# A change to a kernel

A Trainium2 kernel in raw Bass. Each change is traced through the code before it is run; then its result is given, and at the end why.

## The inputs

From the reference program:

~~~python
D_MODEL = 1024
BATCH = 1
SEQ = 256
DEPTH = 2
RET_HEADS = 4
RET_QK_DIM = 128
RET_V_DIM = 256
RET_CHUNK = 128
SB_HEADS = 8
SB_HEAD_DIM = 128
SB_BLOCK = 128
D_FF = 4 * D_MODEL
ROPE_BASE = 10000.0
NORM_EPS = 1e-6
GN_EPS = 1e-5
RET_QK = RET_HEADS * RET_QK_DIM
RET_V = RET_HEADS * RET_V_DIM
SB_W = SB_HEADS * SB_HEAD_DIM
IN_SIZES = (RET_QK, RET_QK, RET_V, RET_V, SB_W, SB_W, SB_W, D_MODEL, D_MODEL)
D_IN = RET_QK * 2 + RET_V * 2 + SB_W * 3 + D_MODEL * 2
DEPTH_2 = 1
D_MIX = D_MODEL
POOL_WINDOWS = (2, 4, 8, 16)
POOL_GROUPS = len(POOL_WINDOWS)
POOL_CH = 64
POOL_WIDTH = POOL_GROUPS * POOL_CH
MAX_WIN = max(POOL_WINDOWS)
HGRN_WIDTH = D_MIX - POOL_WIDTH
HGRN_HEAD_DIM = 128
HGRN_HEADS = HGRN_WIDTH // HGRN_HEAD_DIM
CHUNK = 64
D_FF_2 = 4 * D_MODEL
RMS_EPS = 1e-5
IN_WIDTH = POOL_WIDTH + 4 * HGRN_WIDTH
_drawn_inputs = setup_inputs
def setup_inputs(seed=0):
    out = dict(first_inputs(seed))
    for name, value in second_inputs(seed + 1).items():
        if name != "x":
            out[name + "_2"] = value
    return out
def setup_inputs(seed=0):
    import zlib
    import numpy as np
    out = dict(_drawn_inputs(seed))
    spreads = {}
    factors = {'hgrn_norm_g_2': 2.67}
    for name, (base, spread) in spreads.items():
        noise = np.random.default_rng([zlib.crc32(name.encode()), seed]).standard_normal(out[name].shape)
        drawn = base * np.exp(spread * noise) if base else spread * noise
        out[name] = __import__('jax').numpy.asarray(drawn.astype(out[name].dtype))
    for name, factor in factors.items():
        out[name] = (out[name] * factor).astype(out[name].dtype)
    return out
~~~

## The kernel

This version passes the check below. Parts that the changes do not touch are left out, as marked.

~~~python
import math
from contextlib import ExitStack
import numpy as np
import concourse.bass as bass
from concourse import mybir
F32 = mybir.dt.float32
F32R = mybir.dt.float32r
U32 = mybir.dt.uint32
U8 = mybir.dt.uint8
ALU = mybir.AluOpType
ACT = mybir.ActivationFunctionType
X_AXIS = mybir.AxisListType.X
P = 128
D = 1024
T = 256
TILES = T // P
KT = D // P
DEPTH = 2
HALF = 512
# ... lines 20 to 30 left out
NORM_EPS, RMS_EPS, GN_EPS = 1e-6, 1e-5, 1e-5
# ... lines 32 to 34 left out
LAYER_PIECES = MIX_PIECES + MLP_PIECES
# ... lines 36 to 39 left out
class Place:
    def __init__(self, fixed, *terms):
        self.fixed = fixed + sum(reg * stride for reg, stride in terms if isinstance(reg, int))
        self.terms = tuple(t for t in terms if not isinstance(t[0], int))
    def __add__(self, n):
        return Place(self.fixed + n, *self.terms)
    def slot(self, n):
        assert all(stride % n == 0 for _, stride in self.terms)
        return self.fixed % n
    def count(self, more=0, per=1):
        v = self.fixed // per + more
        for reg, stride in self.terms:
            v = reg * (stride // per) + v
        return v
# ... lines 54 to 67 left out
    before = (s < t).astype(f)
# ... lines 69 to 81 left out
def build(nc, x, w_in, p_ret, p_sb, w_out, w_up, w_down, g_mix, g_mlp, g_final, norm_mix_g_2, w_in_2, pool_w_2,
# ... lines 83 to 85 left out
    with ctx:
# ... lines 87 to 99 left out
        HALVES = slice(0, PIECE // 2), slice(PIECE // 2, PIECE)
# ... lines 101 to 104 left out
        xs = place("xs", [P, TILES, D], F32)
        hT = place("hT", [P, KT, 2 * T], F32R)
        gain = place("gain", [P, 2, D], F32)
        htok_at = at[0]
        htok = place("htok", [P, TILES, D], F32)
        gain_row_at = htok_at + D * 4
        carry = place("carry", [P, 2, 2, T], F32)
        gain_row = place("gain_row", [P, D], F32, gain_row_at)
        ones_row = place("ones_row", [P, P], F32, gain_row_at + D * 4)
        sumsq = place("sumsq", [P, 4], F32)
        wide_sums = place("wide_sums", [P, 4], F32)
        wide_scale = place("wide_scale", [P, 2], F32)
        row_sumsq = place("row_sumsq", [P, 2], F32)
        row_scale = place("row_scale", [P, 2], F32)
        row_bias = place("row_bias", [P, 2], F32)
        meansq = place("meansq", [P, 2], F32)
        rstd = place("rstd", [P, 2], F32)
        powers = place("powers", [P, 2], F32)
        rms_eps = place("rms_eps", [P, 1], F32)
        norm_eps = place("norm_eps", [P, 2], F32)
        gn_eps = place("gn_eps", [P, 1], F32)
        v_sums = place("v_sums", [P, 2 * TILES], F32)
# ... lines 127 to 142 left out
        sbv = place("sbv", [P, TILES, D], F32)
# ... lines 144 to 164 left out
        squares = place("squares", [P, D], F32, squares_at)
        uT = place("uT", [P, 3, 2, 2 * T], F32R, u_at)
        us = place("us", [P, 2, T], F32, y_at)
        junk = place("junk", [P, 2, HALF], F32, y_at)
        usq = place("usq", [P, 2, T], F32, y_at + 2 * T * 4)
        wide = place("wide", [P, TILES, D], F32, squares_at)
        wide_sq = place("wide_sq", [P, TILES, D], F32, squares_at + TILES * D * 4)
# ... lines 172 to 190 left out
        hv = place("hv", [P, TILES, HG_H * P], F32)
        st = place("st", [P, HG_H * TILES, P], F32)
# ... lines 193 to 196 left out
        LB_LOGIT, LB_EXP, LB, ONE_LESS, HNORM, PSCALE, LB_INV, LB_P = range(8)
        ps = ctx.enter_context(nc.psum_tensor("ps", [P, 8, HALF], F32))
        def sem(name):
            return ctx.enter_context(nc.semaphore(name))
        raw_in = [sem(f"raw_in{i}") for i in range(SLOTS)]
        hi_ready = sem("hi_ready")
        lo_ready = sem("lo_ready")
        piece_used = sem("piece_used")
        pair_act = sem("pair_act")
        pair_free = sem("pair_free")
        consts_in, decay_in, masks_in = sem("consts_in"), sem("decay_in"), sem("masks_in")
        x_in = [sem("x_in0"), sem("x_in1")]
        ident_in, row_in, row_spread, first_half = (sem(n) for n in ("ident_in", "row_in", "row_spread", "first_half"))
        gain_in = [sem("gain_in0"), sem("gain_in1")]
        small_set = sem("small_set")
        x_ready, row_gained = sem("x_ready"), sem("row_gained")
# ... lines 213 to 219 stand in the diff
        out_full = sem("out_full")
        down_full = sem("down_full")
        z_full, z_masked, z_abs, sb_exp, softplus, log_beta, neg_log_rest = (
            sem(n) for n in ("z_full", "z_masked", "z_abs", "sb_exp", "softplus", "log_beta", "neg_log_rest"))
        after_full, log_weight, weight_exp, sb_out, sb_hi, sb_lo = (
            sem(n) for n in ("after_full", "log_weight", "weight_exp", "sb_out", "sb_hi", "sb_lo"))
        ret_summed, square_rounded = sem("ret_summed"), sem("square_rounded")
        rest_rounded, rest_split = sem("rest_rounded"), sem("rest_split")
        turned, rope_cos, rope_sin, rope_done = (sem(n) for n in ("turned", "rope_cos", "rope_sin", "rope_done"))
        v_summed, ret_scores, ret_decayed, ret_out, ret_squared, ret_var = (
            sem(n) for n in ("v_summed", "ret_scores", "ret_decayed", "ret_out", "ret_squared", "ret_var"))
        ret_log, ret_rstd, ret_normed, ret_gated, ret_hi, ret_lo = (
            sem(n) for n in ("ret_log", "ret_rstd", "ret_normed", "ret_gated", "ret_hi", "ret_lo"))
        gate_clamped, gate_exp, gate_soft, gate_max, gate_sig, gate_done = (
            sem(n) for n in ("gate_clamped", "gate_exp", "gate_soft", "gate_max", "gate_sig", "gate_done"))
        branch_a, branch_b, merged, merged_hi, merged_lo = (
            sem(n) for n in ("branch_a", "branch_b", "merged", "merged_hi", "merged_lo"))
        u_squared, u_hi, u_lo = (sem(n) for n in ("u_squared", "u_hi", "u_lo"))
        consts2_in, cols_in, pads_zero, pool_w_zero, pool_w_in = (
            sem(n) for n in ("consts2_in", "cols_in", "pads_zero", "pool_w_zero", "pool_w_in"))
        lb_step, pool_step, pool_full, pool_hi = (
            sem(n) for n in ("lb_step", "pool_step", "pool_full", "pool_hi"))
        f_clamped, f_exp, f_soft, f_sig, f_k, f_done, span_done = (
            sem(n) for n in ("f_clamped", "f_exp", "f_soft", "f_sig", "f_k", "f_done", "span_done"))
        silu_clamped, silu_exp, silu_soft, silu_sig, silu_done, g_scaled = (
            sem(n) for n in ("silu_clamped", "silu_exp", "silu_soft", "silu_sig", "silu_done", "g_scaled"))
        q_ready, k_even, k_odd, pairs_full, placed_dve, placed_act = (
            sem(n) for n in ("q_ready", "k_even", "k_odd", "pairs_full", "placed_dve", "placed_act"))
        o_full, o_copied, o_squared, o_mean, o_log, o_rstd, o_normed, o_gated, o_hi, y_lo = (
            sem(n) for n in ("o_full", "o_copied", "o_squared", "o_mean", "o_log", "o_rstd", "o_normed", "o_gated",
                             "o_hi", "y_lo"))
        out_sent = sem("out_sent")
# ... lines 252 to 305 left out
        def _(sp):
# ... lines 307 to 334 left out
            def x_load(t):
                sp.dma_start(xs[:, t, :], xt[t]).then_inc(x_in[t], 16)
# ... lines 337 to 387 left out
            for k in range(MIX2_PIECES):
# ... lines 389 to 393 left out
                if k == 3:
                    gain_load(Place(6), norm_mlp_g_2[0], (x_ready, 4 * 6))
                if k == 3:
                    sp.wait_ge(x_ready, 4 * 6)
# ... lines 398 to 401 left out
            for t in range(TILES):
                for c in range(2):
                    half = slice(c * HALF, (c + 1) * HALF)
                    sp.wait_ge(h_ready, 8 + 4 * 6 + 2 * t + c + 1)
                    sp.dma_start(ot[t][:, half], htok[:, t, half]).then_inc(out_sent, 16)
            sp.wait_ge(out_sent, 16 * 2 * TILES)
        @block.tensor
        def _(pe):
# ... lines 410 to 441 left out
            def hi_products(piece, use, t):
# ... lines 443 to 445 left out
                tokens = slice(t * P, (t + 1) * P)
# ... lines 447 to 471 left out
            def down_products(piece, slot, t, c, first, last_one):
                hi, lo = split_ready(piece)
                for k in range(2):
                    w = slice(k * D + c * HALF, k * D + (c + 1) * HALF)
# ... lines 476 to 483 left out
            def mlp(n, stage, piece, use):
# ... lines 485 to 497 left out
                for t in range(TILES):
# ... lines 499 to 507 left out
            def out_products(piece, i, t, moving):
                hi, lo = split_ready(piece)
                for k in range(4):
                    w = slice(k * HALF, (k + 1) * HALF)
# ... lines 512 to 514 left out
            def out_piece(piece, i, moving=hT):
                for t in range(TILES):
# ... lines 517 to 534 left out
            for L in range(DEPTH):
                mixer_norm = Place(0, (L, 2))
                turn_tile(mixer_norm, 0, 0)
                turn_tile(mixer_norm, 0, 1)
# ... lines 539 to 594 left out
                for k in range(MIX_PIECES):
# ... lines 596 to 598 left out
                    if kind in ("sbv", "rv"):
                        def products(j, t, half):
                            hi, lo = split_ready(piece + j)
                            row = i % 2 + j
                            for kk in (2 * half, 2 * half + 1):
                                w = slice(kk * HALF, (kk + 1) * HALF)
# ... lines 605 to 619 left out
                        if k == 0:
                            at_start = mixer_norm.count(0) * 4
# ... lines 622 to 632 left out
                            turn_tile(mixer_norm, 1, 0)
                            turn_tile(mixer_norm, 1, 1)
# ... lines 635 to 642 left out
                        elif k > 1:
                            for t in range(TILES):
# ... lines 645 to 685 left out
            def pairs(kind, i):
                if kind == "diag":
                    pe.wait_ge(f_k, 2 * (i + 1))
                    pe.wait_ge(silu_done, i + 1)
                    for j in range(4):
                        h, t = 2 * i + j // 2, j % 2
                        c = slice(t * P, (t + 1) * P)
                        last = mm(ps[:, 4 + i, j * P:(j + 1) * P], hk[:, h, c], hq[:, h, c], True, True)
                elif kind == "level":
# ... lines 695 to 703 left out
                    for j in range(HG_H * TILES):
                        tokens = slice((j % 2) * P, (j % 2 + 1) * P)
# ... lines 706 to 717 left out
            def slot(n):
                for kind, i in PAIR_SLOTS.get(n, ()):
                    if kind == "out":
                        pe.wait_ge(placed_act, CROSS - MASKED + 1)
                        for r in range(DIAGS):
                            for j in range(2):
                                h = 2 * r + j
                                o, c = ps[:, 4 + r, j * T:(j + 1) * T], slice(h * P, (h + 1) * P)
# ... lines 726 to 741 left out
            for k in range(MIX2_PIECES):
                kind, i = mixer2_piece(k)
                piece, use = Place(first + k), Place(use0 + k)
                if kind == "v":
                    hi, lo = split_ready(piece)
                    pe.wait_ge(pair_free, use.count(1))
                    for t in range(TILES):
                        if t == 1:
                            slot(2 * k)
                        for kk in range(KT):
                            w = slice(kk * 256, (kk + 1) * 256)
# ... lines 753 to 767 left out
        def _(act):
            def convert(piece):
                s = piece.slot(SLOTS)
                act.wait_ge(raw_in[s], piece.count(1, SLOTS) * 16)
                for half in HALVES:
                    act.activation(w_hi[:, s, half], raw[:, s, half], ACT.Copy).then_inc(hi_ready, 1)
            def carry_cross(piece, use):
                act.wait_ge(piece_used, piece.count(SLOTS + 1))
                b = 2 * use.slot(2)
                act.activation(carry[:, use.slot(2), :, :], ps[:, b:b + 2, T:2 * T], ACT.Copy).then_inc(pair_act, 1)
            def square_sum(n, m, t, c):
                act.wait_ge(x_ready, n.count(0) * 4 + (2 * t + c + 1))
                half = slice(c * HALF, (c + 1) * HALF)
                if t:
# ... lines 782 to 787 stand in the diff
                               ps[:, token_bank(t, c), :].rearrange("p (k c) -> p k c", c=P),
                               ACT.Copy).then_inc(h_hi, 1)
            def mlp(n, h, stage, piece, use, more):
                for t, c in BY_TILE:
                    turned_hi(h, t, c)
                convert(piece + 2)
                for t in range(TILES):
                    act.wait_ge(x_ready, n.count(1) * 4)
                    act.activation(squares[:, :], xs[:, t, :], ACT.Square, scale=D ** -0.5,
                                   accum_out=row_sumsq[:, t:t + 1]).then_inc(row_sq, 1)
                    if t == 0:
                        act.wait_ge(row_sq, stage.count(0) * 2 + 1)
                carry_cross(piece, use)
                convert(piece + 3)
# ... lines 802 to 806 left out
                    for j in range(2):
                        carry_cross(here + 2 * j, u + j)
                        convert(here + (2 * j + 3))
                        convert(here + (2 * j + 4))
                carry_cross(piece + 27, use + 14)
                convert(piece + 30)
                convert(piece + 31)
                carry_cross(piece + 28, use + 15)
                if more:
                    convert(piece + 32)
            act.preload_act_table_set("natural_log_exp_and_others")
            act.wait_ge(small_set, 6)
            for L in range(DEPTH):
# ... lines 820 to 827 stand in the diff
                    act.wait_ge(raw_in[0], 16)
                    act.activation(w_hi[:, 0, HALVES[1]], raw[:, 0, HALVES[1]], ACT.Copy).then_inc(hi_ready, 1)
                turned_hi(mixer_norm, 0, 0)
# ... lines 831 to 838 stand in the diff
                def stage(name, i):
                    pair, head = Place(i, (L, SB_H // 2)), Place(i, (L, RET_H))
                    if name == "sb_scores":
                        act.wait_ge(z_abs, pair.count(1))
                        act.activation(soft[:, :, :], soft[:, :, :], ACT.Exp).then_inc(sb_exp, 1)
                        act.wait_ge(sb_exp, pair.count(1))
                        act.activation(soft[:, :, :], soft[:, :, :], ACT.Ln, bias=1.0).then_inc(softplus, 1)
                    elif name == "sb_rest":
                        act.wait_ge(neg_log_rest, pair.count(1))
                        act.activation(rest_hi[:, :, :], zs[:, :, :], ACT.Copy).then_inc(rest_rounded, 1)
                    elif name == "sb_after":
                        act.wait_ge(log_weight, pair.count(1))
                        act.activation(wts[:, :, :], logw[:, :, :], ACT.Exp).then_inc(weight_exp, 1)
# ... lines 852 to 863 left out
                    elif name == "ret_out":
                        act.wait_ge(ret_out, head.count(1))
                        act.activation(rsq[:, :, :], ps[:, 5, :].rearrange("p (e t) -> p e t", e=2),
                                       ACT.Square).then_inc(ret_squared, 1)
                    elif name == "ret_var":
                        act.wait_ge(ret_var, head.count(1))
                        act.activation(rrstd[:, :], ps[:, 7, 0:T], ACT.Ln, bias=gn_eps[:, 0:1]).then_inc(ret_log, 1)
                        act.wait_ge(ret_log, head.count(1))
                        act.activation(rrstd[:, :], rrstd[:, :], ACT.Exp, scale=-0.5).then_inc(ret_rstd, 1)
                for k in range(MIX_PIECES):
# ... lines 874 to 876 left out
                    if kind in ("sbv", "rv"):
                        if i % 2 == 1:
# ... lines 879 to 883 left out
                            else:
                                act.sem_inc(pair_act, 1)
# ... lines 886 to 890 left out
                    if kind in ("rg", "ga", "gb") and gate_at(kind, i) or (kind, i) == ("psb", 0):
# ... lines 892 to 896 left out
                        act.activation(o, z, ACT.Exp, scale=-1.0).then_inc(gate_sig, 1)
                    if kind in ("rg", "ga", "gb"):
                        z = gtmp[gate_at(kind, i) % 2][:, :, :]
                        act.wait_ge(gate_clamped, gate.count(1))
                        act.activation(z, z, ACT.Exp, scale=-1.0).then_inc(gate_exp, 1)
                        act.wait_ge(gate_exp, gate.count(1))
                        act.activation(z, z, ACT.Ln, bias=1.0).then_inc(gate_soft, 1)
                    if k == 20 and L == 1:
                        act.wait_ge(lb_step, 1)
                        act.activation(hcol[:, LB_EXP, :], hcol[:, LB_EXP, :], ACT.Exp).then_inc(lb_step, 1)
                    for s in stages(k):
                        stage(*s)
                mlp(Place(1, (L, 2)), Place(1, (L, 2)), Place(0, (L, 1)), Place(MIX_PIECES, (L, LAYER_PIECES)),
                    Place(MIX_USES, (L, LAYER_USES)), True)
            first, use0 = DEPTH * LAYER_PIECES, DEPTH * LAYER_USES
            def wide_square(t, c):
                q = slice(c * HALF, (c + 1) * HALF)
# ... lines 914 to 928 stand in the diff
            for t in range(TILES):
                act.wait_ge(rstd_ready, 2 * 2 + (t + 1))
                act.activation(xs[:, t, :], wide[:, t, :], ACT.Copy, scale=rstd[:, t:t + 1]).then_inc(x_ready, 2)
            def taken(piece, use, o, width=T):
                act.wait_ge(piece_used, piece.count(SLOTS + 1))
                b = 2 * use.slot(2)
                act.activation(o, ps[:, b:b + 2, 0:width], ACT.Copy).then_inc(pair_act, 1)
            def forget(i):
                z, e = hz[:, 2 * i:2 * i + 2, :], he[:, 2 * i:2 * i + 2, :]
                act.wait_ge(f_clamped, i + 1)
                act.activation(e, z, ACT.Exp, scale=-1.0).then_inc(f_exp, 1)
                act.wait_ge(f_exp, i + 1)
                act.activation(z, e, ACT.Ln, bias=1.0).then_inc(f_soft, 1)
                act.wait_ge(f_soft, i + 1)
                act.activation(z, z, ACT.Exp, scale=-1.0).then_inc(f_sig, 1)
            def forget_bound(i):
                act.wait_ge(f_k, 2 * (i + 1))
                for h in (2 * i, 2 * i + 1):
                    act.activation(hz[:, h, :], hz[:, h, :], ACT.Identity, scale=hcol[:, ONE_LESS, h:h + 1],
                                   bias=hcol[:, LB, h:h + 1]).then_inc(f_done, 1)
            def silu(n):
                act.wait_ge(silu_clamped, n + 1)
                act.activation(htmp[:, :, :], htmp[:, :, :], ACT.Exp, scale=-1.0).then_inc(silu_exp, 1)
                act.wait_ge(silu_exp, n + 1)
                act.activation(htmp[:, :, :], htmp[:, :, :], ACT.Ln, bias=1.0).then_inc(silu_soft, 1)
                act.wait_ge(silu_soft, n + 1)
                act.activation(htmp[:, :, :], htmp[:, :, :], ACT.Exp, scale=-1.0).then_inc(silu_sig, 1)
            def gate_scale(i):
                act.wait_ge(silu_done, DIAGS + i + 1)
                for h in (2 * i, 2 * i + 1):
                    act.activation(hg[:, h, :], hg[:, h, :], ACT.Copy, scale=hcol[:, HNORM, h:h + 1]).then_inc(g_scaled, 1)
# ... lines 960 to 972 left out
            def put(n):
# ... lines 974 to 982 left out
                for b in range(CHUNK // m):
                    s = slice(2 * m * b, 2 * m * b + m)
                    last = act.activation(st[s, :, 2 * m * b + m:2 * m * (b + 1)], o[s, :, m * b:m * (b + 1)], ACT.Copy)
                last.then_inc(placed_act, 1)
            def scale_rows(r):
                act.wait_ge(o_mean, r + 1)
                v = o_scale[:, 2 * r:2 * r + 2, :]
                act.activation(v, ps[:, 4 + r, :].rearrange("p (h t) -> p h t", h=2), ACT.Ln, scale=T / P,
                               bias=rms_eps[:, 0:1]).then_inc(o_log, 1)
                act.wait_ge(o_log, r + 1)
                act.activation(v, v, ACT.Exp, scale=-0.5).then_inc(o_rstd, 1)
# ... lines 994 to 996 left out
            for k in range(MIX2_PIECES):
                kind, i = mixer2_piece(k)
                piece, use = Place(first + k), Place(use0 + k)
                h2 = slice(2 * i, 2 * i + 2)
# ... lines 1001 to 1008 left out
                if k == 11:
                    for r in range(DIAGS):
                        act.wait_ge(o_full, r + 1)
                        o = ps[:, 4 + r, :].rearrange("p (h t) -> p h t", h=2)
                        act.activation(o_square[:, 2 * r:2 * r + 2, :], o, ACT.Square).then_inc(o_squared, 1)
# ... lines 1014 to 1035 left out
                if k == 11:
                    act.wait_ge(pool_full, 1)
                    act.wait_ge(cols_in, 64)
                    for b in range(2):
                        act.activation(yT[:, b, 0:T], ps[:, 7, b * T:(b + 1) * T], ACT.Copy,
                                       scale=hcol[:, PSCALE, b:b + 1]).then_inc(pool_hi, 1)
                    for r in range(DIAGS):
                        scale_rows(r)
                    round_rows(0)
                if kind in ("q", "g"):
                    silu(i + (DIAGS if kind == "g" else 0))
                    if kind == "g":
                        gate_scale(i)
                if kind == "q":
                    carry_keys(i)
                if k == 7:
                    carry_keys(3)
                if k == 8:
                    carry_keys(5)
                if k == 12:
                    round_rows(1)
                    round_rows(2)
# ... lines 1058 to 1076 stand in the diff
                    pool.wait_ge(row_sq, stage.count(0) * 2 + (t + 1))
                    pool.tensor_tensor(row_sumsq[:, c], row_sumsq[:, c], eps, ALU.add).then_inc(row_mean, 1)
                    pool.wait_ge(row_mean, stage.count(0) * 2 + (t + 1))
                    pool.tensor_tensor(row_scale[:, c], row_sumsq[:, c], powers[:, 1:2], ALU.pow).then_inc(row_ready, 1)
            pool.memset(pool_w[:, :, :], 0.0).then_inc(pool_w_zero, 1)
            pool.memset(powers[:, 0:1], -0.5).then_inc(small_set, 1)
            pool.memset(powers[:, 1:2], -1.0).then_inc(small_set, 1)
            pool.memset(rms_eps[:, :], RMS_EPS).then_inc(small_set, 1)
            pool.memset(gn_eps[:, :], GN_EPS).then_inc(small_set, 1)
            pool.memset(norm_eps[:, 0:1], NORM_EPS).then_inc(small_set, 1)
            pool.memset(norm_eps[:, 1:2], RMS_EPS).then_inc(small_set, 1)
            pool.memset(ones_row[0:1, :], 1.0).then_inc(small_set, 1)
            pool.wait_ge(small_set, 7)
            pool.sem_inc(piece_used, SLOTS)
            pool.sem_inc(pair_free, 2)
# ... lines 1092 to 1099 stand in the diff
                        lbs = [hcol[:, r, :] for r in (LB_LOGIT, LB_EXP, LB, ONE_LESS)]
                        pool.wait_ge(cols_in, 64)
                        pool.tensor_tensor(lbs[1], lbs[0], lbs[0], ALU.subtract).then_inc(lb_step, 1)
                        pool.wait_ge(lb_step, 3)
                        pool.tensor_tensor(hcol[:, LB_P, :], lbs[1], hcol[:, LB_INV, :], ALU.mult).then_inc(lb_step, 1)
                        pool.wait_ge(lb_step, 4)
                        pool.tensor_tensor(lbs[2], hcol[:, LB_P, :], hcol[:, LB_P, :], ALU.subtract).then_inc(lb_step, 1)
                        pool.wait_ge(lb_step, 5)
                        pool.tensor_scalar(lbs[3], lbs[2], -1.0, 1.0, ALU.mult, ALU.add).then_inc(lb_step, 1)
                    done = gate_at(kind, i) - 1 if kind in GATES else -1
                    if 0 <= done < RET_H:
                        pool.wait_ge(gate_sig, Place(done, (L, 12)).count(1))
                        g = gr[:, 2 * done:2 * done + 2, :]
                        pool.tensor_tensor(g, g, gtmp[done % 2][:, :, :], ALU.mult).then_inc(gate_done, 1)
                    for name, i in stages(k):
                        pair = Place(i, (L, SB_H // 2))
                        if name == "ret_out":
                            head = Place(i, (L, RET_H))
                            pool.wait_ge(ret_squared, head.count(1))
                            pool.tensor_tensor(rsq[:, 0, :], rsq[:, 0, :], rsq[:, 1, :], ALU.add).then_inc(ret_summed, 1)
                        elif name == "rotate":
                            pool.wait_ge(turned, Place(i, (L, 2)).count(1))
                            pool.wait_ge(consts_in, 16)
                            v = retqkv[:, :, i, :]
                            pool.tensor_tensor(v, v, rope_c[:, 0:1, :].to_broadcast([P, RET_H, T]),
                                               ALU.mult).then_inc(rope_cos, 1)
                mlp(Place(0, (L, 1)), norm_eps[:, 0:1])
            first = DEPTH * LAYER_PIECES
            for t in range(TILES):
                c = slice(t, t + 1)
                pool.wait_ge(sq_ready, 8 + 2 * (t + 1))
# ... lines 1131 to 1147 stand in the diff
                s = piece.slot(SLOTS)
                for n in halves:
                    half = HALVES[n]
                    dve.wait_ge(hi_ready, piece.count(0) * 2 + (n + 1))
                    last = dve.tensor_tensor(w_lo[:, s, half], raw[:, s, half], w_hi[:, s, half].bitcast(F32),
                                             ALU.subtract)
                if n:
                    last.then_inc(lo_ready, 1)
            def split_lo(o, hi, value):
                return dve.tensor_tensor(o, value, hi.bitcast(F32), ALU.subtract)
            def add_cross(use, o):
                dve.wait_ge(pair_act, use.count(1))
                b = 2 * use.slot(2)
                dve.tensor_tensor(o, ps[:, b:b + 2, 0:T], carry[:, use.slot(2), :, :], ALU.add).then_inc(pair_free, 1)
            def quarter(t, c):
                return slice(c * HALF, (c + 1) * HALF)
            def gained(n, h, m, t, c):
                q = quarter(t, c)
                dve.wait_ge(x_ready, n.count(0) * 4 + (2 * t + c + 1))
                dve.wait_ge(gain_in[h.slot(2)], h.count(1, 2) * 16)
                dve.tensor_tensor(htok[:, t, q], xs[:, t, q], gain[:, h.slot(2), q], ALU.mult).then_inc(row_gained, 1)
            def norm_rows(m, t):
                dve.wait_ge(rstd_ready, m.count(0) * 2 + (t + 1))
                for c in range(2):
                    q = quarter(t, c)
                    dve.wait_ge(row_gained, m.count(0) * 4 + (2 * t + c + 1))
                    dve.tensor_scalar(htok[:, t, q], htok[:, t, q], rstd[:, t:t + 1], None, ALU.mult).then_inc(h_ready, 1)
# ... lines 1175 to 1178 left out
            def down_sum(n, h, stage, piece, t, c):
# ... lines 1180 to 1186 left out
                dve.scalar_tensor_tensor(out=xs[:, t, q], in0=ps[:, 4 + 2 * t + c, :], scalar=row_scale[:, t:t + 1],
                                         in1=xs[:, t, q], op0=ALU.mult, op1=ALU.add).then_inc(x_ready, 1)
            def mlp(n, h, stage, piece, use, more):
                def out_row(t, c):
# ... lines 1191 to 1195 left out
                    dve.tensor_tensor(xs[:, t, q], ps[:, 4 + 2 * t + c, :], xs[:, t, q], ALU.add).then_inc(x_ready, 1)
                    dve.wait_ge(x_ready, n.count(0) * 4 + (2 * t + c + 1))
                    dve.wait_ge(gain_in[n.slot(2)], n.count(1, 2) * 16)
                    dve.tensor_tensor(htok[:, t, q], xs[:, t, q], gain[:, n.slot(2), q], ALU.mult).then_inc(h_ready, 1)
# ... lines 1200 to 1209 left out
                def up(piece, use, i, slot, before=True, ahead=True):
# ... lines 1211 to 1214 left out
                    dve.tensor_tensor(us[:, :, :], ps[:, b:b + 2, 0:T], carry[:, use.slot(2), :, :],
                                      ALU.add).then_inc(pair_free, 1)
                    dve.wait_ge(pair_free, use.count(3))
                    dve.scalar_tensor_tensor(out=usq[:, :, :], in0=us[:, :, :], scalar=0.0, in1=us[:, :, :],
                                             op0=ALU.max, op1=ALU.mult).then_inc(u_squared, 1)
# ... lines 1220 to 1241 left out
            for L in range(DEPTH):
                mixer_norm, here = Place(0, (L, 2)), Place(0, (L, LAYER_PIECES))
                before = (Place(1), Place(1), Place(0), Place(MIX_PIECES))
                def first_rows(t):
                    dve.wait_ge(x_ready, 2 * t + 2)
                    dve.wait_ge(rstd_ready, t + 1)
                    for c in range(2):
                        q = quarter(t, c)
                        dve.wait_ge(row_spread, c + 1)
                        dve.scalar_tensor_tensor(out=htok[:, t, q], in0=xs[:, t, q], scalar=rstd[:, t:t + 1],
                                                 in1=ps[:, 2 + c, :], op0=ALU.mult, op1=ALU.mult).then_inc(h_ready, 1)
                def row(t, c):
                    down_sum(*before, t, c)
                    gained(mixer_norm, mixer_norm, Place(L), t, c)
                if L:
# ... lines 1257 to 1261 left out
                    turned_lo(mixer_norm, 0, 0)
                    turned_lo(mixer_norm, 0, 1)
                    row(1, 1)
                    norm_rows(Place(L), 1)
                else:
                    first_rows(0)
                    convert(here, (0,))
                    turned_lo(mixer_norm, 0, 0)
                    convert(here, (1,))
                    turned_lo(mixer_norm, 0, 1)
                    convert(here + 1)
                    first_rows(1)
                turned_lo(mixer_norm, 1, 0)
                turned_lo(mixer_norm, 1, 1)
                convert(here + 2)
                def stage(name, i):
                    pair, head = Place(i, (L, SB_H // 2)), Place(i, (L, RET_H))
                    if name == "sb_scores":
                        dve.wait_ge(z_full, pair.count(1))
                        dve.scalar_tensor_tensor(out=zs[:, :, :], in0=ps[:, 4:6, 0:CAUSAL], scalar=SB_SCALE,
                                                 in1=mask_c[:, :].unsqueeze(1).to_broadcast([P, 2, CAUSAL]),
                                                 op0=ALU.mult, op1=ALU.add).then_inc(z_masked, 1)
                        dve.wait_ge(z_masked, pair.count(1))
                        dve.scalar_tensor_tensor(out=soft[:, :, :], in0=zs[:, :, :], scalar=-1.0, in1=zs[:, :, :],
                                                 op0=ALU.mult, op1=ALU.min).then_inc(z_abs, 1)
                    elif name == "sb_logs":
# ... lines 1288 to 1293 left out
                        dve.scalar_tensor_tensor(out=zs[:, :, :], in0=zs[:, :, :], scalar=0.0, in1=soft[:, :, :],
                                                 op0=ALU.max, op1=ALU.add).then_inc(neg_log_rest, 1)
# ... lines 1296 to 1306 left out
                    elif name == "rotate":
# ... lines 1308 to 1311 left out
                        dve.tensor_tensor(tmp, tmp, rope_c[:, 1:2, :].to_broadcast([P, RET_H, T]), ALU.mult).then_inc(rope_sin, 1)
                        dve.wait_ge(rope_cos, part.count(1))
                        dve.wait_ge(rope_sin, part.count(1))
                        dve.tensor_tensor(v, v, tmp, ALU.add).then_inc(rope_done, 1)
                    elif name == "ret_scores":
                        dve.wait_ge(ret_scores, head.count(1))
                        dve.wait_ge(decay_in, 16)
                        dve.tensor_tensor(rs[:, :], ps[:, 4, 0:CAUSAL], decay_c[:, i, :], ALU.mult).then_inc(ret_decayed, 1)
                    elif name == "ret_out":
                        dve.wait_ge(ret_squared, head.count(1))
                        dve.wait_ge(gate_done, head.count(1))
                        dve.tensor_tensor(ry[:, i % 2, :, :], ps[:, 5, :].rearrange("p (e t) -> p e t", e=2),
                                          gr[:, 2 * i:2 * i + 2, :], ALU.mult).then_inc(ret_gated, 1)
                    elif name == "ret_var":
# ... lines 1326 to 1328 left out
                        dve.tensor_tensor(y, y, rrstd[:, :].unsqueeze(1).to_broadcast([P, 2, T]), ALU.mult).then_inc(ret_normed, 1)
# ... lines 1330 to 1336 left out
                def gate_larger(n):
                    z = gtmp[n % 2][:, :, :]
                    dve.wait_ge(gate_soft, Place(n, (L, 12)).count(1))
                    dve.scalar_tensor_tensor(out=z, in0=gate_in(n), scalar=-1.0, in1=z, op0=ALU.mult,
                                             op1=ALU.max).then_inc(gate_max, 1)
                for k in range(MIX_PIECES):
# ... lines 1343 to 1345 left out
                    if kind in ("sbv", "rv"):
                        if i % 2 == 1:
# ... lines 1348 to 1352 left out
                            else:
                                b = ps[:, bank:bank + 2, :].rearrange("p t (h c) -> p t h c", h=2)
                                sums = v_sums[:, :].rearrange("p (t h) -> p t h", t=TILES)
                                dve.tensor_reduce(sums, b, X_AXIS, ALU.add).then_inc(v_summed, 1)
                                dve.wait_ge(v_summed, Place(i // 2, (L, 2)).count(1))
                                for t in range(TILES):
                                    last = dve.scalar_tensor_tensor(
                                        out=retqkv[:, 2 * (i // 2):2 * (i // 2) + 2, 2 + t, :],
                                        in0=sums[:, t, :].unsqueeze(2).to_broadcast([P, 2, T]), scalar=-1.0 / T,
                                        in1=b[:, t], op0=ALU.mult, op1=ALU.add)
# ... lines 1363 to 1373 left out
                    elif kind in ("psb", "pret"):
# ... lines 1375 to 1385 left out
                        rows = slice(2 * i, 2 * i + 2)
                        part = Place(i, (L, 4))
                        dve.wait_ge(pair_free, use.count(3))
                        if kind == "psb":
                            dve.tensor_tensor(gates[:, 1, rows, :], gates[:, 1, rows, :], branch,
                                              ALU.mult).then_inc(branch_b, 1)
                        else:
                            dve.tensor_tensor(branch, gates[:, 0, rows, :], branch,
                                              ALU.mult).then_inc(branch_a, 1)
                            dve.wait_ge(branch_a, part.count(1))
                            dve.tensor_tensor(branch, gates[:, 1, rows, :], branch,
                                              ALU.add).then_inc(merged, 1)
# ... lines 1398 to 1420 left out
                        stage(*s)
                mlp(Place(1, (L, 2)), Place(1, (L, 2)), Place(0, (L, 1)), Place(MIX_PIECES, (L, LAYER_PIECES)),
                    Place(MIX_USES, (L, LAYER_USES)), True)
            first, use0 = DEPTH * LAYER_PIECES, DEPTH * LAYER_USES
            dve.wait_ge(gain_in[0], 3 * 16)
            def wide_sum(t, c):
                q = quarter(t, c)
                down_sum(Place(3), Place(3), Place(1), Place(first - MLP_PIECES), t, c)
                dve.wait_ge(x_ready, 4 * 4 + (2 * t + c + 1))
                dve.tensor_tensor(wide[:, t, q], xs[:, t, q], gain[:, 0, q], ALU.mult).then_inc(wide_ready, 1)
            def wide_gained(t, c):
                q = quarter(t, c)
                dve.wait_ge(wide_ready, 2 * t + c + 1)
# ... lines 1434 to 1440 stand in the diff
                    dve.tensor_scalar(htok[:, t, q], htok[:, t, q], wide_scale[:, t:t + 1], None,
                                      ALU.mult).then_inc(h_ready, 1)
            wide_sum(0, 0)
            wide_sum(0, 1)
            wide_gained(0, 0)
            wide_gained(0, 1)
            wide_rows(0)
            wide_sum(1, 0)
            turned_lo(Place(4), 0, 0)
            turned_lo(Place(4), 0, 1)
            wide_sum(1, 1)
            wide_gained(1, 0)
            wide_gained(1, 1)
# ... lines 1454 to 1458 left out
            def forget_in(i, use):
# ... lines 1460 to 1463 left out
                else:
                    dve.wait_ge(pair_act, use.count(1))
                    dve.sem_inc(pair_free, 1)
                dve.tensor_scalar(z, z, GATE_FLOOR, None, ALU.max).then_inc(f_clamped, 1)
            def keys(i):
# ... lines 1469 to 1471 left out
                for h in (2 * i, 2 * i + 1):
                    dve.scalar_tensor_tensor(out=hk[:, h, :], in0=he[:, h, :], scalar=hcol[:, ONE_LESS, h:h + 1],
                                             in1=hz[:, h, :], op0=ALU.mult, op1=ALU.mult).then_inc(f_k, 1)
            def span(n):
# ... lines 1476 to 1480 left out
                dve.tensor_tensor(spans[n][:, :, :].rearrange("p h b -> p (h b)"), two[:, :, 0], two[:, :, 1],
                                  ALU.mult).then_inc(span_done, 1)
            def next_keys(n):
# ... lines 1484 to 1493 left out
                if n == CROSS - 1:
                    dve.tensor_tensor(k_cross[:, :, 0:m], k_level(n)[:, :, 0:m],
                                      spans[n][:, :, 1:2].to_broadcast([P, HG_H, m]), ALU.mult).then_inc(k_even, 1)
                else:
                    dve.tensor_tensor(blocks(k_level(n + 1), m, 0), blocks(k_level(n), m, 0), other(n, 1),
                                      ALU.mult).then_inc(k_even, 1)
            def silu_in(n, v, use):
                dve.wait_ge(pair_act, use.count(1))
                dve.sem_inc(pair_free, 1)
# ... lines 1503 to 1505 left out
            def silu_out(n, v):
                dve.wait_ge(silu_sig, n + 1)
                dve.tensor_tensor(v, v, htmp[:, :, :], ALU.mult).then_inc(silu_done, 1)
            def first_query(i):
                h2 = slice(2 * i, 2 * i + 2)
                dve.wait_ge(silu_done, i + 1)
                dve.wait_ge(f_done, 2 * (i + 1))
                dve.tensor_tensor(qp[:, h2, :], hq[:, h2, :], hz[:, h2, :], ALU.mult).then_inc(q_ready, 1)
            def next_query(n):
# ... lines 1515 to 1519 left out
                if n == CROSS - 1:
                    dve.tensor_tensor(qp[:, :, P + m:T], qp[:, :, P + m:T], spans[n][:, :, 2:3].to_broadcast([P, HG_H, m]),
                                      ALU.mult).then_inc(q_ready, 1)
                else:
                    q = blocks(qp[:, :, :], m, 1)
                    dve.tensor_tensor(q, q, other(n, 0), ALU.mult).then_inc(q_ready, 1)
            def put_diagonal(r):
                dve.wait_ge(pairs_full, r + 1)
                dve.tensor_tensor(st[:, 4 * r:4 * r + 4, :], ps[:, 4 + r, :].rearrange("p (j c) -> p j c", c=P),
                                  ident.unsqueeze(1).to_broadcast([P, 4, P]), ALU.mult).then_inc(placed_dve, 1)
            def put(n):
# ... lines 1531 to 1537 left out
                dve.copy_predicated(
                    out=st[:, :, :].rearrange("p j (b two m) -> p j b two m", two=2, m=m)[:, :, :, 1, :],
                    mask=mask.unsqueeze(1).to_broadcast([P, HG_H * TILES, CHUNK // m, m]),
                    data=o.rearrange("p (j b m) -> p j b m", b=CHUNK // m, m=m)).then_inc(placed_dve, 1)
            def window(j):
# ... lines 1543 to 1548 left out
                b = slice(0 if j < 2 else 1, 2)
                dve.tensor_tensor(pads[:, j + 1, b, PAD:], pads[:, j, b, PAD:], pads[:, j, b, PAD - w:PAD + T - w],
                                  ALU.add).then_inc(pool_step, 1)
            def pool_means():
                dve.wait_ge(pool_step, 4)
                for g in range(len(WINDOWS)):
                    rows = slice(64 * (g % 2), 64 * (g % 2) + 64)
                    dve.tensor_tensor(pmix[rows, g // 2, :], pads[rows, g + 1, g // 2, PAD:],
                                      counts_c[rows, g // 2, :], ALU.mult).then_inc(pool_step, 1)
# ... lines 1558 to 1560 left out
            def normed(r):
# ... lines 1562 to 1564 left out
                dve.tensor_tensor(v, v, o_scale[:, 2 * r:2 * r + 2, :], ALU.mult).then_inc(o_normed, 1)
            def gated(r):
                v, hs = ho[:, 2 * r:2 * r + 2, :], slice(2 * r, 2 * r + 2)
                dve.wait_ge(o_normed, r + 1)
                dve.wait_ge(g_scaled, 2 * (r + 1))
                dve.tensor_tensor(v, v, hg[:, hs, :], ALU.mult).then_inc(o_gated, 1)
# ... lines 1571 to 1574 left out
            for k in range(MIX2_PIECES):
                kind, i = mixer2_piece(k)
                piece, use = Place(first + k), Place(use0 + k)
                h2 = slice(2 * i, 2 * i + 2)
# ... lines 1579 to 1606 left out
                elif kind in ("pool", "v"):
                    dve.wait_ge(pair_act, use.count(1))
                    dve.sem_inc(pair_free, 1)
# ... lines 1610 to 1643 left out
                if k == 11:
                    dve.wait_ge(pool_hi, 2)
                    for b in range(2):
                        dve.scalar_tensor_tensor(out=yT[:, b, T:2 * T], in0=ps[:, 7, b * T:(b + 1) * T],
                                                 scalar=hcol[:, PSCALE, b:b + 1], in1=yT[:, b, 0:T].bitcast(F32),
                                                 op0=ALU.mult, op1=ALU.subtract).then_inc(y_lo, 1)
# ... lines 1650 to 1661 left out
            dve.wait_ge(x_ready, 4 * 6)
            mlp(Place(6), Place(5), Place(2), Place(first + MIX2_PIECES), Place(use0 + MIX2_USES), False)
            last_mlp = (Place(6), Place(5), Place(2), Place(first + MIX2_PIECES))
            for t in range(TILES):
# ... lines 1666 to 1674 left out
def kernel(**inputs):
# ... lines 1676 to 1682 left out
    args.append(nc.dram_tensor("out_0_dram", (1, T, D), F32, kind="ExternalOutput").ap())
    build(nc, *args)
    return _run(nc, [arrays], core_ids=[0]).results[0]["out_0_dram"]
~~~

## The check

Each version is built for the chip and then run in the instruction-level simulator with its race detector on. The run must end, and the outputs must be finite and agree with the reference within bounds. A version can fail by a data race, a semaphore race, a deadlock, NaN or inf, wrong values, a read of memory that it has not written, or a refusal by the build. The simulator fills memory that was never written with NaN and refuses most reads of bytes that still belong to an earlier tile.

## Change 1, to the kernel above

~~~diff
--- before.py
+++ after.py
@@ -213,7 +213,7 @@
         sq_ready = sem("sq_ready")
         wide_ready, wide_sq_ready, wide_step = (sem(n) for n in ("wide_ready", "wide_sq_ready", "wide_step"))
         mean_ready = sem("mean_ready")
-        rstd_ready = sem("rstd_ready")
+        rstd_ready, root_log, wide_log, wide_root = (sem(n) for n in ("rstd_ready", "root_log", "wide_log", "wide_root"))
         h_ready = sem("h_ready")
         h_hi, h_lo, row_sq, row_mean, row_ready = (sem(n) for n in ("h_hi", "h_lo", "row_sq", "row_mean", "row_ready"))
         h_turned = sem("h_turned")
@@ -782,6 +782,23 @@
                     act.wait_ge(sq_ready, m.count(0) * 4 + c + 1)
                 act.activation(junk[:, c, :], xs[:, t, half], ACT.Square, scale=D ** -0.5,
                                accum_out=sumsq[:, 2 * t + c:2 * t + c + 1]).then_inc(sq_ready, 1)
+            def inverse_root(n, t, bias):
+                c = slice(t, t + 1)
+                act.activation(rstd[:, c], sumsq[:, 2 * t + 1:2 * t + 2], ACT.Ln, bias=bias).then_inc(root_log, 1)
+                act.wait_ge(root_log, 2 * n + t + 1)
+                act.activation(rstd[:, c], rstd[:, c], ACT.Exp, scale=-0.5).then_inc(rstd_ready, 1)
+            def norm_root(n, m, t):
+                act.wait_ge(sq_ready, m.count(0) * 4 + 2 * (t + 1))
+                act.wait_ge(mean_ready, m.count(0) * 2 + (t + 1))
+                inverse_root(n, t, meansq[:, t:t + 1])
+            def first_root(t):
+                act.wait_ge(x_ready, 2 * (t + 1))
+                if t:
+                    act.wait_ge(sq_ready, 2)
+                act.activation(junk[:, :, :].rearrange("p a b -> p (a b)"), xs[:, t, :], ACT.Square, scale=D ** -0.5,
+                               accum_out=sumsq[:, 2 * t + 1:2 * t + 2]).then_inc(sq_ready, 2)
+                act.wait_ge(sq_ready, 2 * (t + 1))
+                inverse_root(0, t, norm_eps[:, 0:1])
             def turned_hi(h, t, c):
                 act.wait_ge(h_turned, h.count(0) * 4 + (2 * t + c + 1))
                 act.activation(hT[:, 4 * c:4 * c + 4, t * P:(t + 1) * P],
@@ -820,8 +837,12 @@
                 mixer_norm, here = Place(0, (L, 2)), Place(0, (L, LAYER_PIECES))
                 if L:
                     convert(here + 1)
-                square_sum(mixer_norm, Place(L), 0, 0)
-                square_sum(mixer_norm, Place(L), 0, 1)
+                if L:
+                    square_sum(mixer_norm, Place(L), 0, 0)
+                    square_sum(mixer_norm, Place(L), 0, 1)
+                    norm_root(L, Place(L), 0)
+                else:
+                    first_root(0)
                 if not L:
                     act.wait_ge(first_half, 16)
                     act.activation(w_hi[:, 0, HALVES[0]], raw[:, 0, HALVES[0]], ACT.Copy).then_inc(hi_ready, 1)
@@ -831,8 +852,12 @@
                 turned_hi(mixer_norm, 0, 1)
                 if not L:
                     convert(here + 1)
-                square_sum(mixer_norm, Place(L), 1, 0)
-                square_sum(mixer_norm, Place(L), 1, 1)
+                if L:
+                    square_sum(mixer_norm, Place(L), 1, 0)
+                    square_sum(mixer_norm, Place(L), 1, 1)
+                    norm_root(L, Place(L), 1)
+                else:
+                    first_root(1)
                 turned_hi(mixer_norm, 1, 0)
                 turned_hi(mixer_norm, 1, 1)
                 convert(here + 2)
@@ -914,15 +939,24 @@
                 act.wait_ge(wide_ready, 2 * t + c + 1)
                 act.activation(wide_sq[:, t, q], wide[:, t, q], ACT.Square, scale=D ** -0.5,
                                accum_out=wide_sums[:, 2 * t + c:2 * t + c + 1]).then_inc(wide_sq_ready, 1)
+            def wide_inverse(t):
+                v = wide_scale[:, t:t + 1]
+                act.wait_ge(wide_sq_ready, 2 * (t + 1))
+                act.wait_ge(wide_step, t + 1)
+                act.activation(v, wide_sums[:, 2 * t + 1:2 * t + 2], ACT.Ln, bias=row_bias[:, t:t + 1]).then_inc(wide_log, 1)
+                act.wait_ge(wide_log, t + 1)
+                act.activation(v, v, ACT.Exp, scale=-0.5).then_inc(wide_root, 1)
             for c in range(2):
                 square_sum(Place(4), Place(2), 0, c)
                 wide_square(0, c)
+            wide_inverse(0)
             convert(Place(first + 1))
             turned_hi(Place(4), 0, 0)
             turned_hi(Place(4), 0, 1)
             for c in range(2):
                 square_sum(Place(4), Place(2), 1, c)
                 wide_square(1, c)
+            wide_inverse(1)
             turned_hi(Place(4), 1, 0)
             turned_hi(Place(4), 1, 1)
             convert(Place(first + 2))
@@ -1058,19 +1092,15 @@
             mlp(Place(6), Place(5), Place(2), Place(first + MIX2_PIECES), Place(use0 + MIX2_USES), False)
             for t, c in BY_TILE:
                 square_sum(Place(7), Place(3), t, c)
+                if c:
+                    norm_root(2, Place(3), t)
         @block.gpsimd
         def _(pool):
-            def scales(m, eps, arriving=False):
+            def means(m, eps):
                 for t in range(TILES):
-                    c = slice(t, t + 1)
-                    if arriving:
-                        pool.wait_ge(x_in[t], 16)
-                        pool.sem_inc(x_ready, 2)
-                    pool.wait_ge(sq_ready, m.count(0) * 4 + 2 * (t + 1))
-                    pool.tensor_scalar(meansq[:, c], sumsq[:, 2 * t:2 * t + 1], sumsq[:, 2 * t + 1:2 * t + 2], eps,
-                                       ALU.add, ALU.add).then_inc(mean_ready, 1)
-                    pool.wait_ge(mean_ready, m.count(0) * 2 + (t + 1))
-                    pool.tensor_tensor(rstd[:, c], meansq[:, c], powers[:, 0:1], ALU.pow).then_inc(rstd_ready, 1)
+                    pool.wait_ge(sq_ready, m.count(0) * 4 + 2 * t + 1)
+                    pool.tensor_scalar(meansq[:, t:t + 1], sumsq[:, 2 * t:2 * t + 1], eps, None,
+                                       ALU.add).then_inc(mean_ready, 1)
             def mlp(stage, eps):
                 for t in range(TILES):
                     c = slice(t, t + 1)
@@ -1092,8 +1122,14 @@
             pool.sem_inc(h_ready, 8)
             pool.sem_inc(gain_in[0], 16)
             pool.sem_inc(row_gained, 4)
+            pool.sem_inc(mean_ready, 2)
             for L in range(DEPTH):
-                scales(Place(L), NORM_EPS, arriving=not L)
+                if L:
+                    means(Place(L), NORM_EPS)
+                else:
+                    for t in range(TILES):
+                        pool.wait_ge(x_in[t], 16)
+                        pool.sem_inc(x_ready, 2)
                 for k in range(MIX_PIECES):
                     kind, i = mixer_piece(k)
                     if k == 20 and L == 1:
@@ -1131,17 +1167,14 @@
                 pool.tensor_scalar(meansq[:, c], sumsq[:, 2 * t:2 * t + 1], sumsq[:, 2 * t + 1:2 * t + 2], NORM_EPS,
                                    ALU.add, ALU.add).then_inc(mean_ready, 1)
                 pool.wait_ge(mean_ready, 4 + (t + 1))
-                pool.tensor_scalar(row_bias[:, c], meansq[:, c], RMS_EPS, None, ALU.mult).then_inc(wide_step, 1)
-                pool.wait_ge(wide_sq_ready, 2 * (t + 1))
-                pool.wait_ge(wide_step, 3 * t + 1)
-                pool.tensor_scalar(wide_scale[:, c], wide_sums[:, 2 * t:2 * t + 1], wide_sums[:, 2 * t + 1:2 * t + 2],
-                                   row_bias[:, c], ALU.add, ALU.add).then_inc(wide_step, 1)
-                pool.wait_ge(wide_step, 3 * t + 2)
-                pool.tensor_tensor(wide_scale[:, c], wide_scale[:, c], powers[:, 0:1], ALU.pow).then_inc(wide_step, 1)
+                pool.wait_ge(wide_sq_ready, 2 * t + 1)
+                pool.tensor_scalar(row_bias[:, c], meansq[:, c], RMS_EPS, wide_sums[:, 2 * t:2 * t + 1],
+                                   ALU.mult, ALU.add).then_inc(wide_step, 1)
                 pool.tensor_tensor(rstd[:, c], meansq[:, c], powers[:, 0:1], ALU.pow).then_inc(rstd_ready, 1)
+            pool.wait_ge(wide_sq_ready, 4)
             pool.memset(pads[:, :, :, 0:PAD], 0.0).then_inc(pads_zero, 1)
             mlp(Place(2), norm_eps[:, 1:2])
-            scales(Place(3), RMS_EPS)
+            means(Place(3), RMS_EPS)
         @block.vector
         def _(dve):
             def convert(piece, halves=(0, 1)):
@@ -1434,7 +1467,7 @@
                 dve.wait_ge(gain_in[1], 3 * 16)
                 dve.tensor_tensor(htok[:, t, q], wide[:, t, q], gain[:, 1, q], ALU.mult).then_inc(row_gained, 1)
             def wide_rows(t):
-                dve.wait_ge(wide_step, 3 * (t + 1))
+                dve.wait_ge(wide_root, t + 1)
                 for c in range(2):
                     q = quarter(t, c)
                     dve.wait_ge(row_gained, 8 + (2 * t + c + 1))
~~~

### Trace

**Step 1. Hunks in order.**
- Semaphores: `root_log`, `wide_log` and `wide_root` are added.
- ACT helpers: `inverse_root`, `norm_root` and `first_root` touch `junk`, `sumsq`, `meansq`, `rstd`, `sq_ready`, `mean_ready`, `root_log` and `rstd_ready`.
- ACT layer start: L=0 uses `first_root(t)`. L=1 uses two `square_sum` calls, then `norm_root(L, Place(L), t)`.
- ACT wide part: `wide_inverse(t)` touches `wide_scale`, `wide_sums`, `row_bias`, `wide_step`, `wide_log` and `wide_root`.
- ACT end: `norm_root(2, Place(3), t)` runs after c=1.
- Pool: `scales` becomes `means`, and `sem_inc(mean_ready, 2)` is added. L=0 only forwards `x_in` to `x_ready`.
- Pool wide part: `row_bias` takes in the first `wide_sums` column, `wide_step` rises once per tile, and a wait `wide_sq_ready >= 4` precedes the `pads` memset.
- DVE: `wide_rows` waits on `wide_root`.

**Step 2. `sq_ready` counts.** L=0: `first_root(0)` adds 2 (value 2) and `first_root(1)` adds 2 (value 4). L=1 gives 5, 6, 7, 8, wide gives 9 to 12, and the last norm 13 to 16. The waits are `m.count(0) * 4 + 2 * (t + 1)`: 6 and 8 for m=1, 14 and 16 for m=3. In `means` they are `4m + 2t + 1`: 5, 7, 13, 15. Squares are issued as (0,0), (0,1), (1,0), (1,1), so value 5 means column 0 is written and value 7 means column 2. The wide wait `8 + 2 * (t + 1)` is 10, then 12. The old four-per-norm total survives. An engine increment of 2 also appears in `.then_inc(x_ready, 2)`.

**Step 3. `mean_ready`.** Has the missing L=0 contribution shifted later waits? The start adds 2; `means(Place(1))` gives 3 and 4; wide gives 5 and 6; `means(Place(3))` gives 7 and 8. Waits: ACT at L=1 `2 + t + 1` is 3, 4; pool wide `4 + (t + 1)` is 5, 6; ACT at the end is 7, 8. All increments come from pool, so no foreign increment can meet a wait.

**Step 4. `rstd_ready` now has two incrementing engines.** ACT gives 1 to 4, pool 5 and 6, ACT 7 and 8. Could pool's 5 arrive before ACT's 4? Pool's wide step waits for `sq_ready >= 10`, whose ninth and tenth increments follow ACT's L=1 `Exp` in ACT's queue, and the Trainium skill page on PSUM calls the ScalarE queue strict FIFO. Independently, DVE `norm_rows(Place(L), 1)` waits for 4 before any L=1 MLP result can feed `x_ready`, which those squares need. For ACT's 7, ACT has itself waited `2 * 2 + (t + 1)` up to 6. The increments are ordered.

**Step 5. `root_log`.** The wait is `2 * n + t + 1`: n=0 gives 1, 2; n=1 gives 3, 4; n=2 gives 5, 6. The calls pass 0, L=1 and 2, while the sequence of norms using it is three long. Passing 2 beside `Place(3)` is right because the wide norm does not touch `root_log`. Each `Exp` therefore waits for its own `Ln`.

**Step 6. `first_root` data.** `junk` is [128, 2, 512]; flattened it is [128, 1024], matching `xs[:, t, :]`. `accum_out` goes to `sumsq` column 1 or 3 and is the full row mean square. The `Ln` reads that column after `sq_ready >= 2(t+1)`, with bias `norm_eps[:, 0:1]`, so the result is (mean + 1e-6)^-0.5, as before. Who wrote `norm_eps`? It is the fifth `small_set` memset, and ACT waits for 6. The second trip rewrites `junk` after `sq_ready >= 2`. For `xs`, ACT waits `x_ready >= 2(t+1)`: pool adds 2 only after `x_in[t]` reaches 16, in the order t=0, 1.
DVE's later use of `junk`'s bytes as `us` follows its wait for `rstd_ready` 2.

**Step 7. `norm_root` data.** At L=1, t=0, pool writes `meansq[:, 0]` = `sumsq[:, 0]` + 1e-6, then ACT forms Ln(`sumsq[:, 1]` + `meansq[:, 0]`). Both addends and one eps are present. At the end eps is 1e-5, the former argument.
Is `sumsq[:, 0]` overwritten by wide squares while pool still reads it? ACT waited for `mean_ready >= 3` in between; column 2 is covered by 4. After wide, ACT waits for `rstd_ready` 5 and 6, which pool issues after its `sumsq` reads are confirmed by `mean_ready`. Does pool rewrite `meansq` at wide before ACT's L=1 `Ln` has read it? That `Ln` was waited for through `root_log`, ahead of the square giving `sq_ready` 9. The old contents of `rstd` at L=1 were read by DVE before its x_ready increments that ACT's squares await.

**Step 8. Wide part.** ACT's order for t=0 is square c=0, `wide_square` c=0, the same for c=1, then `wide_inverse(0)`. Pool t=0: `sq_ready` 10, `meansq`, `mean_ready` 5, `wide_sq_ready >= 1`, then `row_bias` = `meansq` * 1e-5 + `wide_sums[:, 0]`, giving `wide_step` 1. ACT waits `wide_sq_ready >= 2` and `wide_step >= 1`, then takes Ln(`wide_sums[:, 1]` + `row_bias`). For t=1 the waits are 12, 6, 3, then 4 and 2, with columns 2 and 3. The sum equals the removed three-term sum. `wide_log` goes 1, 2; DVE `wide_rows` waits `wide_root` 1, 2 before using `wide_scale`. Pool's new operands are one immediate and one [P,1] SBUF column, all fp32 in SBUF.

**Step 9. Removed waits.** The `pads` memset formerly came after `wide_sq_ready >= 4`. In the new loop pool only reaches 3, so a fourth `wide_sq` write could still be in flight; `pool.wait_ge(wide_sq_ready, 4)` closes exactly that gap. The layout of `pads` is in left-out lines, but the set of finished `wide_sq` writes is preserved.

**Step 10. Cycles.** At L=1, ACT blocks on `mean_ready` 3. Pool reaches `means` after `mlp(Place(0))`, whose `row_sq` increments ACT issued earlier. Tile 1 needs DVE `row(1, 1)`, which follows `turned_lo` for tile 0; that needs ACT `turned_hi`, placed after `norm_root` for tile 0 only. DVE supplies the tile-0 rows earlier (its first calls are left out). In the wide part `wide_inverse(0)` needs only `wide_sum(0, 0)` and `wide_sum(0, 1)`, and `wide_inverse(1)` comes after tile 0's `turned_hi`. At L=0, ACT's first wait depends only on pool and a DMA. At the end pool needs `sq_ready` 13 before ACT needs `mean_ready` 7. No cycle appears.

**Step 11. Tables and accuracy.** The set `natural_log_exp_and_others` is preloaded and Ln and Exp already run under it. The Trainium skill page on activation LUTs measures exp at up to 165 ULP, around 1e-5 relative, a uniform factor per row. The same Ln/Exp root already serves `rrstd` and `o_scale`. Three added semaphores stay within the 256 on the core, of which some are reserved, as far as the printed list shows.

**Step 12. Weighing.** No fault survives. The riskiest access is ACT's `Ln` reading pool's `meansq` and `row_bias`, closed by the `mean_ready` wait in `norm_root` and the `wide_step` wait in `wide_inverse`. Remaining doubt lies in left-out users of `wide_step` and in tolerance. The forecast is a pass.

Verdict before the run: it passes the check (chance of passing: 88 in 100).

### Result

The version passed the check. It also gave the right result on a Trainium2 chip.

## Why change 1 passed

A near version failed with a data race:

~~~text
RaceCondition: Single-core race (core 0)
WRITE(pads_129) without proper synchronization with prior op WRITE(wide_sq_105) which is Activation instruction #599, but this WRITE is only synchronized with Activation instructions through #598.
Prior Instruction I-7213 : ACT Activation wait:S[wide_ready]>=4 out=[dt.float32@wide_sq_105_set+1536:[[2048, 128], [1, 512]], dt.float32@wide_sums_60_set+3:[[4, 128], [1, 1]]] in=[dt.float32@wide_104_set+1536:[[2048, 128], [1, 512]], 0, 0.03125, 0] func=ActivationFunctionType.Square  update:S[wide_sq_ready]++1
Current Instruction I-7631 :  PL Memset out=[dt.float32@pads_129_set:[[2720, 128], [272, 10], [1, 16]]] mode=Const constant=0  update:S[pads_zero]++1
~~~

From that version to this one:

~~~diff
--- before.py
+++ after.py
@@ -1093,4 +1093,6 @@
             for t, c in BY_TILE:
                 square_sum(Place(7), Place(3), t, c)
+                if c:
+                    norm_root(2, Place(3), t)
         @block.gpsimd
         def _(pool):
@@ -1170,4 +1172,5 @@
                                    ALU.mult, ALU.add).then_inc(wide_step, 1)
                 pool.tensor_tensor(rstd[:, c], meansq[:, c], powers[:, 0:1], ALU.pow).then_inc(rstd_ready, 1)
+            pool.wait_ge(wide_sq_ready, 4)
             pool.memset(pads[:, :, :, 0:PAD], 0.0).then_inc(pads_zero, 1)
             mlp(Place(2), norm_eps[:, 1:2])
~~~

The easiest break is the `pads` memset on Pool. The removed code waited `wide_sq_ready, 2 * (t + 1)`, so it reached 4 before the memset. The new loop waits `2 * t + 1`, at most 3. `pool.wait_ge(wide_sq_ready, 4)` restores the fourth.

The near version lacks that line. Its message names the pair: the memset of `pads_129` against ACT's Square I-7213. That Square waits `wide_ready` >= 4 and writes `wide_sq` at +1536 (1024 + 512) and `wide_sums` +3, so it is `wide_square(1, 1)`. Pool was ordered only through #598, likely `square_sum` for t=1, c=1, issued just before it and covered by Pool's `sq_ready` wait of 12. The message implies that the two tensors share bytes; the placement of `pads` is left out. The rule comes from the message: a write must be ordered after the earlier write of the same bytes.

The other hunk supplies `rstd_ready` 7 and 8, which the final norm lacked; its effect alone is not run. The roots split with Pool hold because ACT waits for Pool's `mean_ready` or `wide_step`, and both addends and the eps reach each such `Ln`. The L=0 roots in `first_root` take nothing from Pool per tile but `x_ready`: one Square gives the whole sum, and the bias is `norm_eps`, which `small_set` covers.

The trace in hindsight. The forecast was right. Step 9 decided it: Pool's loop "only reaches 3", and the added wait for 4 orders the last `wide_sq` write before the memset. The near run confirms that exact pair. Recounted: `sq_ready` 4, 8, 12, 16; `mean_ready` 2, 4, 6, 8; `rstd_ready` 1 to 4 from ACT, 5 and 6 from Pool, 7 and 8 from ACT. Step 9 rested on the left-out placement of `pads`, and step 10 on DVE's left-out first calls at L=1. The simulator result settles accuracy and left-out users of `wide_step` for these inputs. Step 12 ranked `meansq` and `row_bias` as riskiest; the near run shows the `pads` overlap deserved that place.

To carry over. When a reduction is split between engines and a wait's count drops, list the later writes on that engine that relied on the higher count, such as a memset over shared bytes, and check that each still has a wait for the last write.
